# A change to a kernel

A Trainium2 kernel in raw Bass. Each change is traced through the code before it is run; then its result is given, and at the end why.

## The inputs

From the reference program:

~~~python
D_MODEL = 1024
BATCH = 1
SEQ = 256
DEPTH = 1
DEC_BATCH = 1
DEC_SEQ = 1024
PAST_LEN = 256
GRID_W = 64
HEAD_DIM = 64
D_A = 512
H_A = D_A // HEAD_DIM
D_B = 512
H_B = D_B // HEAD_DIM
R_DECAY = 64
R_ICLR = 64
R_GATE = 128
WIN_ROWS = 8
WIN_COLS = 16
D_FF = 2816
N_MOD = 6
D_IN = 3 * D_A + R_DECAY + R_ICLR + R_GATE + 3 * D_B + 2 * D_MODEL
EPS = 1e-6
GN_EPS = 64e-5
DECAY_SCALE = 0.606531
NEG_INF = -1e30
Q_BLOCK = 128
ATTN_SCALE = HEAD_DIM ** -0.5
kernel_name = "hybrid_rwkv7_natten_prefix_denoise_step"
_drawn_inputs = setup_inputs
def setup_inputs(seed: int = 0) -> dict:
    key = jax.random.key(seed)
    ks = jax.random.split(key, 31)
    nrm = lambda i, shape, scale=1.0: scale * jax.random.normal(ks[i], shape, jnp.float32)
    conv_center = jnp.array([0.0, 1.0, 0.0], jnp.float32)[None, :, None]
    return {
        'x_prompt': nrm(0, (BATCH, SEQ, D_MODEL)),
        'x_sample': nrm(1, (DEC_BATCH, DEC_SEQ, D_MODEL)),
        'c': nrm(2, (DEC_BATCH, D_MODEL)),
        'cache_k': nrm(3, (DEC_BATCH, DEPTH, H_B, PAST_LEN, HEAD_DIM)),
        'cache_v': nrm(4, (DEC_BATCH, DEPTH, H_B, PAST_LEN, HEAD_DIM)),
        'state_rwkv': nrm(5, (DEC_BATCH, DEPTH, 2, H_A, HEAD_DIM, HEAD_DIM), 0.5),
        'c_ctx': nrm(6, (D_MODEL,)),
        'norm1_g': 1.0 + nrm(7, (DEPTH, D_MODEL), 0.02),
        'norm2_g': 1.0 + nrm(8, (DEPTH, D_MODEL), 0.02),
        'w_ada': nrm(9, (DEPTH, D_MODEL, N_MOD * D_MODEL), 0.5 * D_MODEL ** -0.5),
        'b_ada': nrm(10, (DEPTH, N_MOD * D_MODEL), 0.01),
        'w_in': nrm(11, (DEPTH, D_MODEL, D_IN), D_MODEL ** -0.5),
        'conv_rkv': conv_center + nrm(12, (DEPTH, 3, 3 * D_A), 0.3),
        'decay_w0': nrm(13, (DEPTH, 2, D_A), 0.5),
        'decay_up': nrm(14, (DEPTH, 2, R_DECAY, D_A), 0.5 * R_DECAY ** -0.5),
        'iclr_a0': nrm(15, (DEPTH, 2, D_A), 0.5),
        'iclr_up': nrm(16, (DEPTH, 2, R_ICLR, D_A), 0.5 * R_ICLR ** -0.5),
        'gate_up': nrm(17, (DEPTH, R_GATE, D_A), R_GATE ** -0.5),
        'k_k': 0.85 + nrm(18, (DEPTH, D_A), 0.1),
        'k_a': 1.0 + nrm(19, (DEPTH, D_A), 0.1),
        'r_k': nrm(20, (DEPTH, H_A, HEAD_DIM), 0.5),
        'gn_w': 1.0 + nrm(21, (DEPTH, D_A), 0.02),
        'gn_b': nrm(22, (DEPTH, D_A), 0.01),
        'rel_bias': nrm(23, (DEPTH, H_B, 2 * WIN_ROWS - 1, 2 * WIN_COLS - 1), 0.5),
        'w_out_a': nrm(24, (DEPTH, D_A, D_MODEL), D_A ** -0.5),
        'w_out_b': nrm(25, (DEPTH, D_B, D_MODEL), D_B ** -0.5),
        'w_out': nrm(26, (DEPTH, D_MODEL, D_MODEL), D_MODEL ** -0.5),
        'w_ffn_up': nrm(27, (DEPTH, D_MODEL, 2 * D_FF), D_MODEL ** -0.5),
        'conv_ffn': conv_center + nrm(28, (DEPTH, 3, D_FF), 0.3),
        'w_ffn_down': nrm(29, (DEPTH, D_FF, D_MODEL), D_FF ** -0.5),
        'norm_f_g': 1.0 + nrm(30, (D_MODEL,), 0.02),
    }
def setup_inputs(seed=0):
    import zlib
    import numpy as np
    out = dict(_drawn_inputs(seed))
    spreads = {}
    factors = {'cache_k': 52.024,
     'cache_v': 43.92,
     'state_rwkv': 8.0,
     'norm2_g': 8.0,
     'k_k': 11.069,
     'gn_w': 33.308,
     'gn_b': 63.964,
     'rel_bias': 58.749,
     'norm_f_g': 2.749}
    for name, (base, spread) in spreads.items():
        noise = np.random.default_rng([zlib.crc32(name.encode()), seed]).standard_normal(out[name].shape)
        drawn = base * np.exp(spread * noise) if base else spread * noise
        out[name] = __import__('jax').numpy.asarray(drawn.astype(out[name].dtype))
    for name, factor in factors.items():
        out[name] = (out[name] * factor).astype(out[name].dtype)
    return out
~~~

## The kernel

This version passes the check below. Parts that the changes do not touch are left out, as marked.

~~~python
import concourse.bass as bass
from concourse import mybir
from concourse.alu_op_type import AluOpType as ALU
from contextlib import ExitStack, contextmanager
import numpy as np
F32 = mybir.dt.float32
F32R = mybir.dt.float32r
ACT = mybir.ActivationFunctionType
AX = mybir.AxisListType
P = 128
D = 1024
KB = D // P
CTX, LAT = 256, 1024
T = CTX + LAT
TB = T // P
HD = 64
NP = 4
# ... lines 18 to 22 left out
NDR = 2 * WIN_R - 1
NDC = 2 * WIN_C - 1
# ... lines 25 to 28 left out
C = 64
NC_CTX, NC = CTX // C, T // C
HB = C // 2
SEGS = [(0, 256), (256, 512), (768, 512)]
B_Q, B_K, B_V, B_GA, B_GB = 14, 18, 22, 26, 34
# ... lines 34 to 47 left out
        at, n = CONSTS[name]
# ... lines 49 to 60 left out
    before = [s < t, s > t]
# ... lines 62 to 75 left out
class Steps:
    def __init__(self, eng, sem):
        self.eng, self.sem, self.base, self.n = eng, sem, 0, 0
    def step(self, ins):
        ins.then_inc(self.sem, 1)
        self.n += 1
# ... lines 82 to 88 left out
        before = self.n
# ... lines 90 to 96 left out
def build(nc, dram):
    ctx = ExitStack()
    with ctx:
        def sem(name):
            return ctx.enter_context(nc.semaphore(name))
        WORDS = 53200
        MEMORY_AT = -(-nc.sbuf_base // 32) * 32
        placed = []
        PS = ctx.enter_context(nc.psum_tensor("PS", [P, 8, 512], F32))
# ... lines 106 to 115 left out
        class Space:
            def __init__(self, at):
                self.at = at
            def __call__(self, *dims, dtype=F32):
                v = view(self.at, *dims, dtype=dtype)
                self.at += int(np.prod(dims))
                return v
# ... lines 123 to 143 left out
        gram_mask = const("gram", NP, 2, 64)
        gram_far = const("gram_far", NP, 2, 64)
        near = const("near", 2, HB)
        eye = const("eye")
# ... lines 148 to 153 left out
        RING = WORDS - 6 * KB * P
# ... lines 155 to 163 left out
        LO_AT = AFTER_YB + 12 * T
        h_full = view(LO_AT, KB, T)
        hL = view(LO_AT, KB, T, dtype=F32R)
        UPPER = LO_AT + KB * T
# ... lines 168 to 235 left out
        def unit_keys(u):
# ... lines 237 to 239 left out
            src = [(vtok, 2 + r0 // 2 + b) for b in range(4)] if r0 % 2 == 0 else \
# ... lines 241 to 244 left out
        rkv = s3(12, T)
# ... lines 246 to 257 left out
        NX = 4 * NP
# ... lines 259 to 272 left out
        E = g3(2, NX, C)
        PX2 = g3(NX, C)
        MS = PX2
        KS = g3(NX, C)
        Bp = g3(NX, C)
        assert g3.at == LO_AT, (g3.at, LO_AT)
        g3 = Space(UPPER + T)
# ... lines 280 to 285 stand in the diff
        Bt, Kt = wk(2 * NP, C), wk(2 * NP, C)
        Vt = wk(2 * NP, C)
        Q = wk(2 * NP, C)
        FY = wk(2 * 2, NP, C)
# ... lines 290 to 301 stand in the diff
        A_, R_, B_, K_ = range(4)
        wk = Space(RING)
        SI = wk(2 * NP, C)
        S0 = wk(2 * NP, C)
        NUNIT = 2 * NC
        yb_kept = sem("yb_kept")
        w_in = [sem(f"w_in{s}") for s in range(2)]
        w_split, w_used = sem("w_split"), sem("w_used")
        TILES = [12] + list(range(4, 8)) + list(range(4)) + list(range(8, 12)) + [13] + list(range(B_GA, B_GA + 2 * KB))
        CONVS, XG, GATES = range(1, 13), 13, range(14, 30)
# ... lines 312 to 318 stand in the diff
        inv_back, inv_in = sem("inv_back"), sem("inv_in")
        kksq_ready, kksum_done, norm_ready, inv_ready, kk_ready = (
            sem(n) for n in ("kksq_ready", "kksum_done", "norm_ready", "inv_ready", "kk_ready"))
        code_done, sig_done, e_ready, exps_done, keys_ready = (
# ... lines 323 to 335 stand in the diff
        var_done, gn_done, gn_out, gate_done, ya_ready = (
            sem(n) for n in ("var_done", "gn_done", "gn_out", "gate_done", "ya_ready"))
        def chunk_at(d, i):
            if d == 0:
                return i * C
            return (NC_CTX - 1 - i) * C if i < NC_CTX else (NC_CTX + NC - 1 - i) * C
# ... lines 342 to 345 left out
        def halves(j, h):
            return slice(64 * h, 64 * h + 64), slice(64 * (h ^ j % 2), 64 * (h ^ j % 2) + 64)
        def two_banks(b, at=0):
            return PS[:, b:b + 2, at:at + NP * C].rearrange("p e (k t) -> p e k t", t=C)
        def by_parity(v):
            return v.rearrange("p (k e) t -> p e k t", e=2)
# ... lines 352 to 387 left out
        WF = WO + KB // 2
        NG = FB // 2
# ... lines 390 to 410 left out
        def _(sp):
# ... lines 412 to 433 left out
            def attention(i):
# ... lines 435 to 443 left out
                for hh in range(2):
                    rb = dram["rel"]
                    win = rb[bass.ds(i * (2 * NDR * NDC) + hh * NDR * NDC, 1)]
                    src = bass.AP(win.tensor, win.offset, [[1, 64], [NDC, NDR], [1, 64]])
# ... lines 448 to 472 left out
            kept = dram["rkv_kept"].rearrange("p (n t) -> p n t", t=T)
            def store_tile(t):
                if t in CONVS:
                    sp.wait_ge(conv_done, t)
                    dst = kept[:, TILES[t], :]
                else:
                    sp.wait_ge(z_out, t + 1)
                    dst = dram["sxg_kept"] if t == XG else dram["gates_kept"][t - GATES[0]]
                sp.dma_start(dst, stage[:, t % 2, :]).then_inc(stage_out[t % 2], 16)
            def load_keys(u):
# ... lines 483 to 486 left out
                for j in range(NP):
                    sp.dma_start(KS.rearrange("p (c j) t -> p j c t", j=NP)[:, j],
                                 kept[:, 4 + j, at:at + 4 * C].rearrange("p (c t) -> p c t", t=C)).then_inc(ks_in, 16)
            def load_reads(u):
# ... lines 491 to 494 left out
                for c in range(4):
                    sp.dma_start(RS[c // 2][:, c % 2 * NP:(c % 2 + 1) * NP, :], kept[:, 0:4, at + c * C:at + (c + 1) * C]).then_inc(rs_in, 16)
            def store_operands(u):
                _, d, at = window(u)
                sp.wait_ge(keys_ready, u + 1)
                for n, src in ((A_, E[:, 0]), (R_, E[:, 1]), (B_, Bp), (K_, SG[:, 0])):
                    sp.dma_start(dram["ops_kept"][d, :, at // C:at // C + 4, n * NP * C:(n + 1) * NP * C],
                                 src.rearrange("p (c j) t -> p c (j t)", j=NP)).then_inc(ops_out, 16)
            def store_blocks(u):
                b, d, _ = window(u)
                sp.wait_ge(ms_copied, u + 1)
                for q in range(4):
                    at = d * 64 + q * NX
                    sp.dma_start(dram["blocks_kept"][b, at:at + NX, :].rearrange("x (s t) -> s x t", t=HB),
                                 MS[HB * q:HB * q + HB, :, HB * (q % 2):HB * (q % 2) + HB]).then_inc(m_out, 16)
# ... lines 510 to 516 stand in the diff
                for d in range(2):
                    at = window(2 * b + d)[2] // C * NP * HB
# ... lines 519 to 527 stand in the diff
                    sp.wait_ge(gk_done, i)
                sp.wait_ge(ops_out, 128 * (i // 4 + 1))
                for d in range(2):
                    sp.dma_start(FX[:, 2 * d:2 * d + 2].rearrange("p a j t -> p (a j t)"),
                                 dram["ops_kept"][d, :, chunk_at(d, i) // C, 0:2 * NP * C]).then_inc(fx_in, 16)
            def load_keys_b(i):
                if i >= 1:
                    sp.wait_ge(bk_done, i)
                for d in range(2):
                    sp.dma_start(FBK[:, 2 * d:2 * d + 2].rearrange("p a j t -> p (a j t)"),
                                 dram["ops_kept"][d, :, chunk_at(d, i) // C, 2 * NP * C:4 * NP * C]).then_inc(fbk_in, 16)
            def load_values(i):
                if i >= 1:
                    sp.wait_ge(vt_done, i)
# ... lines 542 to 559 stand in the diff
                    if u >= 1:
                        store_operands(u - 1)
                    if u < NG_UNITS:
                        load_keys(u)
                if t - 1 in UNIT_SLOT:
                    load_reads((t - 1 - UNIT_SLOT[0]) // 2)
                if t + 3 < len(TILES):
                    load_tile((t + 3) % 2, w_in_block(TILES[t + 3]), t + 2)
                if t >= 2:
# ... lines 569 to 578 stand in the diff
                    load_grams(0)
                    load_keys_b(0)
                    load_values(0)
                if t == 29:
                    sp.wait_ge(w_split, len(TILES) - 1)
                    sp.dma_start(SI, dram["state"].rearrange("d j p k -> p (d j) k")).then_inc(state_in, 16)
            def load_mix(n, q):
                if n >= 1:
# ... lines 587 to 608 stand in the diff
            sp.wait_ge(rh_out, NC)
            sp.wait_ge(s_ready, NC)
            sp.dma_start(sxg, dram["sxg_kept"]).then_inc(gate_in, 16)
            sp.wait_ge(st_read, 2)
# ... lines 613 to 666 left out
        def _(pe):
            mm = pe.matmul
# ... lines 669 to 786 left out
            def products(b, lhs, rhs):
                for j in range(2 * NP):
                    ins = by_head(j, bank(b)[:, j, :], lhs[:, j, :], rhs[:, j, :])
                return ins
# ... lines 791 to 808 left out
            def near_gram(u):
                d = u % 2
                out = PS[:, 6:8, :].rearrange("p e (x t) -> p e x t", t=C)
                lhs, rhs = (Bp, E[:, 0]) if d == 0 else (E[:, 0], Bp)
# ... lines 813 to 883 left out
            Y_BANK, STATE_BANK, RHS_BANK, TURN_BANK = 0, 6, 2, 4
            def at_bank(b, j):
                return two_banks(b)[:, j % 2, j // 2, :]
            def outputs_of_state():
                for j in ODD + EVEN:
                    for h in range(2):
                        f, _ = halves(j, h)
                        ins = mm(at_bank(Y_BANK, j)[f], S[f, j, :], FY[f, 2 * (j // NP) + 1, j % NP, :], start=j < 2, stop=False,
# ... lines 892 to 906 stand in the diff
                    for j in range(2 * NP):
                        for h in range(2):
# ... lines 909 to 914 stand in the diff
                    for h in range(2):
                        f, t = halves(j, h)
                        ins = mm(at_bank(RHS_BANK, j)[t], FY[f, 2 * (j // NP), j % NP, :], S[f, j, :], start=j < 2, stop=False,
                                 skip_group_check=True)
                return ins
            def rhs_of_values(group):
                for j in group:
                    for h in range(2):
                        _, t = halves(j, h)
                        ins = mm(at_bank(RHS_BANK, j)[t], GK[t, 0, j, :], Vt[t, j, :], start=False, stop=True, skip_group_check=True)
                return ins
            def hold(*waits):
# ... lines 927 to 933 stand in the diff
                hold((fx_in, loads), (fbk_in, loads))
                gram(0, 2).then_inc(gb_done, 1)
                if not first:
                    hold((u_out, i), (ys_done, i))
                    outputs_of_tokens().then_inc(y_done, 1)
                    state_update().then_inc(st_done, 1)
                    hold((vt_out, i))
                gram(1, 4).then_inc(gk_done, 1)
                if not first:
# ... lines 943 to 954 stand in the diff
                rhs_of_values(EVEN)
                hold((rh_begun, after))
                rhs_of_values(ODD).then_inc(rh_done, 1)
                hold((bk_out, after))
                outputs_of_state().then_inc(ys_done, 1)
            pe.wait_ge(z_out, len(TILES))
# ... lines 961 to 976 stand in the diff
            pe.wait_ge(u_out, NC)
            pe.wait_ge(ys_done, NC)
# ... lines 979 to 981 left out
            pe.wait_ge(s_ready, NC)
            pe.wait_ge(rh_out, NC)
            for j in range(NP):
                if j >= 1:
                    pe.wait_ge(yc_ready, 3 * j)
                for g, (t0, n) in enumerate(SEGS):
                    mm(PS[:, g, 0:n], same, ya[:, j, t0:t0 + n], start=True, stop=True).then_inc(mean_done, 1)
# ... lines 989 to 991 left out
                for g, (t0, n) in enumerate(SEGS):
                    mm(PS[:, 3 + g, 0:n], same, kTr[:, j, t0:t0 + n], start=True, stop=True).then_inc(mean_done, 1)
# ... lines 994 to 1017 left out
            def first(n):
# ... lines 1019 to 1106 left out
            def ffn_down(i, slots):
                tile, _ = down_at(i)
                last = isinstance(i, int) and i == NG
# ... lines 1110 to 1154 left out
        def _(act):
# ... lines 1156 to 1178 left out
            def attention(i):
                for g, (t0, n) in enumerate(SEGS):
                    act.wait_ge(proj_done, i * PROJ + 1 + g + 1)
                    src = PS[:, g, 0:n].rearrange("p (u t) -> p u t", t=64)
                    dst = qbd[:, t0 // 64:(t0 + n) // 64, :]
# ... lines 1184 to 1335 left out
            def flat(v):
                return v.rearrange("p j n -> p (j n)")
            def act_u(n):
                act.wait_ge(u_done, n + 1)
                act.activation(flat(U), PS[:, 6, :], ACT.Copy).then_inc(u_out, 1)
            def keep_grams(i):
                act.wait_ge(fx_in, 32 * (i + 1))
                if i >= 1:
                    act.wait_ge(ys_done, i)
                act.activation(FY, FX, ACT.Copy).then_inc(fy_ready, 1)
            def act_pair(i):
# ... lines 1347 to 1349 left out
                if i == 0:
                    act.wait_ge(st_turned, 1)
                    act.activation(flat(S0), PS[:, 6, :], ACT.Copy).then_inc(st_read, 1)
                act.wait_ge(bk_done, i + 1)
                if i >= 1:
                    act.wait_ge(st_done, i)
                A.step(act.activation(by_parity(Bt), two_banks(0), ACT.Copy))
                act.activation(by_parity(Kt), two_banks(0, NP * C), ACT.Copy).then_inc(bk_out, 1)
# ... lines 1358 to 1364 stand in the diff
            for i in range(NC):
                act_pair(i)
            act_u(NC - 1)
            act.wait_ge(st_turned, 2)
            act.activation(flat(SI), PS[:, 6, :], ACT.Copy).then_inc(st_read, 1)
# ... lines 1370 to 1375 left out
            for g, (t0, n) in enumerate(SEGS):
                act.wait_ge(inv_back, g + 1)
                act.activation(norm8b[0:8, t0:t0 + n], PS[0:8, g, 0:n], ACT.Copy).then_inc(inv_in, 1)
            def first(n):
                return isinstance(n, int) and n == 0
            for k in range(KB):
                act.wait_ge(mix_ready, k + 1)
                act.activation(mixH[:, k, :], mix[:, k, :], ACT.Copy).then_inc(mix_rounded, 1)
# ... lines 1384 to 1396 left out
            def ffn_values(i, odd, slot):
                f = i * 2 + odd
                _, used = up_at(i, odd)
                act.wait_ge(w_used, used + 1)
                if not first(i):
                    act.wait_ge(uconv_ready, f - 1)
                for g, (t0, m) in enumerate(SEGS):
                    at = t0 + (1 if g == 0 else 2)
                    ins = act.activation(upad[:, odd, at:at + m], PS[:, g, 0:m], ACT.Copy)
                    if g < 2:
                        A.step(ins)
                    else:
                        ins.then_inc(u_copied, 1)
                act.wait_ge(uconv_ready, f + 1)
# ... lines 1411 to 1417 stand in the diff
                for i, even_slot in ((j * 2 + 1, 2), (j * 2 + 2, 1)):
                    ffn_values(i, 0, even_slot)
# ... lines 1420 to 1432 left out
        def _(dve):
            V = Steps(dve, dve_steps)
            stt, tt, ts = dve.scalar_tensor_tensor, dve.tensor_tensor, dve.tensor_scalar
# ... lines 1436 to 1438 left out
            tt(silu, cond_sig, cond_raw, ALU.mult).then_inc(cond_ready, 1)
# ... lines 1440 to 1477 left out
            def attention(i):
# ... lines 1479 to 1499 left out
                for t in range(NU + 3):
# ... lines 1501 to 1524 left out
                    if t >= 3:
                        u = t - 3
                        dve.wait_ge(o_done, i * NU + u + 2)
                        for h in range(2):
                            dst = ybT[:, bass.ds(i, 1), u * 64:(u + 1) * 64].rearrange("p a t -> p (a t)")
# ... lines 1530 to 1561 left out
            def flat(v):
                return v.rearrange("p j n -> p (j n)")
# ... lines 1564 to 1579 left out
            def unit_keys(u):
# ... lines 1581 to 1596 left out
                for n in range(2):
                    part = E[:, 1, n * NX // 2:(n + 1) * NX // 2, :]
                    ins = tt(part, RS[n], part, ALU.mult)
                    if n == 0:
                        V.step(ins)
                    else:
                        ins.then_inc(keys_ready, 1)
# ... lines 1604 to 1610 stand in the diff
                for p in rows:
                    n = HB - p
                    tmp = X_TMP[:, 0:p * n].rearrange("p (s t) -> p s t", t=n)
                    V.link(tt(tmp, M32[:, 0:p, p:p + 1].to_broadcast([P, p, n]), X32[:, p:p + 1, p:HB].to_broadcast([P, p, n]), ALU.mult))
                    V.link(tt(X32[:, 0:p, p:HB], X32[:, 0:p, p:HB], tmp, ALU.add))
            def end_solve():
                dve.tensor_copy(M32, X32.rearrange("p s t -> p t s")).then_inc(solve_done, 1)
            ROWS_BACK = list(range(HB - 1, 0, -1))
            dve.wait_ge(yb_kept, 16)
            V.link(ts(ka_rest, par("k_a"), -1.0, 1.0, ALU.mult, ALU.add))
            for t in range(1, len(TILES) + 1):
# ... lines 1622 to 1625 left out
                if t - 1 in UNIT_SLOT:
                    if t - 1 == UNIT_SLOT[0]:
                        dve.wait_ge(cleared, 3)
                    unit_sums((t - 1 - UNIT_SLOT[0]) // 2)
                if t - 1 in CONVS:
# ... lines 1631 to 1637 stand in the diff
                    if t == SOLVE_SLOT[b][1]:
                        solve(ROWS_BACK[15:])
                        end_solve()
# ... lines 1641 to 1654 stand in the diff
                    at = chunk_at(d, n)
                    yc = by_parity(ya[:, :, at:at + C])
                    tt(yc, yc, two_banks(0)[:, :, 2 * d:2 * d + 2, :], ALU.add).then_inc(y_out, 1)
            def dve_state(n):
# ... lines 1659 to 1661 left out
                last = S if n != NC_CTX - 1 else S_KEPT
                ends = [PEND[:, 2 * (n // 4) + d, (n % 4 if d == 0 else 3 - n % 4) * NP:(n % 4 if d == 0 else 3 - n % 4) * NP + NP] for d in range(2)]
                for d in range(2):
# ... lines 1665 to 1667 left out
                    else:
                        ins.then_inc(s_ready, 1)
                if last is S_KEPT:
                    V.settle()
                    dve.wait_ge(st_read, 1)
# ... lines 1673 to 1702 stand in the diff
                    dve.wait_ge(mean_done, 6 * j + g + 1)
                    stt(ya[:, j, t0:t0 + n], PS[:, g, 0:n], -1.0 / HD, ya[:, j, t0:t0 + n], ALU.mult, ALU.add) \
                        .then_inc(yc_ready, 1)
                for g, (t0, n) in enumerate(SEGS):
                    dve.wait_ge(mean_done, 6 * j + g + 4)
                    tt(vT[:, j, t0:t0 + n], PS[:, 3 + g, 0:n], vT[:, j, t0:t0 + n], ALU.mult).then_inc(bonus_out, 1)
# ... lines 1709 to 1713 left out
            for j in range(NP):
# ... lines 1715 to 1720 left out
                for g, (t0, n) in enumerate(SEGS):
                    dve.wait_ge(gate_done, 3 * j + g + 1)
                    tt(ya[:, j, t0:t0 + n], ya[:, j, t0:t0 + n], PS[:, 3 + g, 0:n], ALU.mult).then_inc(ya_ready, 1)
# ... lines 1724 to 1777 left out
            def ffn_values(i, odd, slot):
# ... lines 1779 to 1791 left out
                dve.wait_ge(w_used, used + 2)
# ... lines 1793 to 1798 left out
            def ffn_adds(i):
                _, used = down_at(i)
                for n in range(KB):
                    dve.wait_ge(w_used, used + (n + 1))
                    if n == 0 and not (isinstance(i, int) and i == 1):
                        dve.wait_ge(down_out, (i - 1) * KB)
                    for g, (t0, m) in enumerate(SEGS):
# ... lines 1806 to 1808 left out
                        if g < 2:
                            V.step(ins)
                        else:
                            ins.then_inc(down_out, 1)
            def ffn_turn(i, even_slot):
# ... lines 1814 to 1820 stand in the diff
            ffn_turn(2, 1)
            with V.loop(1, (NG - 1) // 2, 52) as j:
                ffn_turn(j * 2 + 1, 2)
# ... lines 1824 to 1827 left out
            for b in range(TB):
# ... lines 1829 to 1833 left out
                stt(y_tok[:, b % 4, :], banks, tstat[:, 1, b:b + 1], gain_f, ALU.mult, ALU.mult).then_inc(y_ready, 1)
        @block.gpsimd
        def _(pool):
            G = Steps(pool, pool_steps)
# ... lines 1838 to 1846 left out
            def split_tile(s, loads, used, src=None):
                src = raw[s] if src is None else src
                pool.wait_ge(w_in[0 if src is raw[0] else 1], loads * 16)
                if used is not None:
                    pool.wait_ge(w_used, used)
                G.link(pool.tensor_tensor(hi[s], src, ones_tile, ALU.mult))
                pool.tensor_tensor(lo[s], src, hi[s], ALU.subtract).then_inc(w_split, 1)
# ... lines 1854 to 1857 left out
            pool.memset(zpad[:, :, :], 0.0).then_inc(cleared, 1)
            pool.memset(RESET, 1.0).then_inc(cleared, 1)
            pool.wait_ge(cleared, 2)
            pool.memset(RESET.rearrange("p (j t) -> p j t", t=C)[:, :, 0:1], 0.0).then_inc(cleared, 1)
# ... lines 1862 to 1872 stand in the diff
            for n in range(KB):
                m = n + 2
# ... lines 1875 to 1880 left out
                else:
                    pool.wait_ge(x1sq_added, n)
                    pool.tensor_tensor(x1sq_sum, x1sq_sum, x1sq, ALU.add).then_inc(x1sq_added, 1)
            pool.wait_ge(ms_done, 1)
            pool.memset(upad[:, :, :], 0.0).then_inc(cleared, 1)
            def split_up(i, odd):
                _, used = up_at(i, odd)
                turn = WF + 1 + odd if isinstance(i, int) and i == 0 else i * 3 + (WF + 2 * odd)
# ... lines 1889 to 1896 left out
            def split_down(i, slots=(0, 1)):
                _, used = down_at(i)
                turn = i * 3 + (WF if isinstance(i, int) and i == NG else WF + 1)
# ... lines 1900 to 1919 left out
def kernel(**inputs):
# ... lines 1921 to 1923 left out
    one = {k: a[k][0] for k in ("w_ada", "b_ada", "w_in", "conv_rkv", "decay_w0", "decay_up", "iclr_a0", "iclr_up",
                                "gate_up", "k_k", "k_a", "r_k", "gn_w", "gn_b", "rel_bias", "w_out_a", "w_out_b",
                                "w_out", "w_ffn_up", "conv_ffn", "w_ffn_down", "norm1_g", "norm2_g")}
    def blocks(w):
# ... lines 1928 to 1933 left out
        at, n = PARAMS[name]
# ... lines 1935 to 1947 left out
    ins = {
        "consts": constants(),
        "params": params,
        "x": np.concatenate([a["x_prompt"][0], a["x_sample"][0]]).reshape(TB, P, D),
        "w_ada": one["w_ada"].T.reshape(48, P, D),
        "cond": np.concatenate([a["c_ctx"], a["c"][0]]).reshape(1, 2 * D),
# ... lines 1954 to 1969 left out
    arrays, dram = {}, {}
    for name, v in ins.items():
        arrays[f"in_{name}"] = np.ascontiguousarray(v)
        dram[name] = nc.dram_tensor(f"in_{name}", v.shape, mybir.dt.from_np(v.dtype), kind="ExternalInput").ap()
    for name, shape in outs.items():
        dram[name] = nc.dram_tensor(f"out_{name}", shape, F32, kind="ExternalOutput").ap()
    dram["start"] = nc.dram_tensor("start", (1, 64), F32).ap()
    dram["sxg_kept"] = nc.dram_tensor("sxg_kept", (P, T), F32).ap()
    dram["rkv_kept"] = nc.dram_tensor("rkv_kept", (P, 12 * T), F32).ap()
    dram["gates_kept"] = nc.dram_tensor("gates_kept", (2 * KB, P, T), F32).ap()
    dram["ops_kept"] = nc.dram_tensor("ops_kept", (2, P, NC, 4 * NP * C), F32).ap()
    dram["blocks_kept"] = nc.dram_tensor("blocks_kept", (NC // 4, P, HB * HB), F32).ap()
    dram["solved_kept"] = nc.dram_tensor("solved_kept", (2, P, 2, NC * NP * HB), F32).ap()
    dram["yb_kept"] = nc.dram_tensor("yb_kept", (P, NP * T), F32).ap()
# ... lines 1984 to 1990 left out
~~~

## The check

Each version is built for the chip and then run in the instruction-level simulator with its race detector on. The run must end, and the outputs must be finite and agree with the reference within bounds. A version can fail by a data race, a semaphore race, a deadlock, NaN or inf, wrong values, a read of memory that it has not written, or a refusal by the build. The simulator fills memory that was never written with NaN and refuses most reads of bytes that still belong to an earlier tile. The race detector takes semaphore waits and drains, with what follows from them, as order. Queue order serves between TensorE's matmuls and transposes, except in the row-tile case below; on another engine it does not order a compute instruction's write after an earlier compute instruction's read, whatever the distance. It also counts as data races, when nothing orders them, two engines on one PSUM bank and 32-partition quadrant, reads included; two matmuls from different row tiles of one tiling mode into one bank and quadrant; and two Pool instructions in which different Q7 cores both read or both write the same 16 partitions, the cores being counted from each operand's start partition. A wait on an engine's compute instruction covers its earlier compute instructions. Most reads of SBUF or PSUM bytes last written under another tensor's name are refused, padding included.

## Change 1, to the kernel above

~~~diff
--- before.py
+++ after.py
@@ -280,6 +280,11 @@
         codes = g3(2, NP * P)
         RESET = g3(NX * C // 2)
         assert g3.at + NX * C // 2 <= RING
+        wk = Space(UPPER + T)
+        S = wk(2 * NP, C)
+        solved = [wk(2, 2 * NP, HB)]
+        DX = wk(2, 2 * NP, C)
+        assert wk.at <= RING
         wk = Space(FREE)
         GB = wk(2, 2 * NP, C)
         GK = wk(2, 2 * NP, C)
@@ -290,12 +295,9 @@
         Z = wk(2 * NP, C)
         RH, U = wk(2 * NP, C), wk(2 * NP, C)
         S_KEPT = wk(2 * NP, C)
+        solved_1 = wk(2, 2 * NP, HB)
         assert wk.at <= FREE + KB * T, wk.at
-        wk = Space(UPPER + T)
-        S = wk(2 * NP, C)
-        wk.at += 2 * NP * C
-        DX = wk(2, 2 * NP, C)
-        assert wk.at <= RING
+        solved.append(solved_1)
         wk = Space(FREE + KB * T)
         FX, FBK, FV = wk(2 * 2, NP, C), wk(2 * 2, NP, C), wk(2 * NP, C)
         assert wk.at <= FREE + KB * T + 2 * ZP
@@ -312,7 +314,8 @@
         NG_UNITS = 2 * NC // 4
         UNIT_SLOT = [9 + 2 * u for u in range(NG_UNITS)]
         NBATCH = NC // 4
-        SOLVE_SLOT = [(15 + 4 * b, 17 + 4 * b) for b in range(NBATCH - 1)]
+        SOLVE_SLOT = [(15 + 4 * b, 17 + 4 * b) for b in range(NBATCH - 2)]
+        SOLVE_FROM, SOLVED_BY = (0, 8), (7, 15)
         gate_in, state_in, cleared = sem("gate_in"), sem("state_in"), sem("cleared")
         w_round, z_out, conv_done = sem("w_round"), sem("z_out"), sem("conv_done")
         stage_out = [sem(f"stage_out{s}") for s in range(2)]
@@ -323,13 +326,14 @@
             sem(n) for n in ("code_done", "sig_done", "e_ready", "exps_done", "keys_ready"))
         ks_in, rs_in, ops_out, near_done, ms_copied, m_out, m_in, solve_done, solved_out = (
             sem(n) for n in ("ks_in", "rs_in", "ops_out", "near_done", "ms_copied", "m_out", "m_in", "solve_done", "solved_out"))
-        fx_in, fbk_in, fv_in, dx_in, fy_ready = (sem(n) for n in ("fx_in", "fbk_in", "fv_in", "dx_in", "fy_ready"))
+        fx_in, fbk_in, fv_in, solved_in, fy_ready = (sem(n) for n in ("fx_in", "fbk_in", "fv_in", "solved_in", "fy_ready"))
         gb_done, gk_done, far_out, gb_out, gk_out = (sem(n) for n in ("gb_done", "gk_done", "far_out", "gb_out", "gk_out"))
         vt_done, vt_out, bk_done, bk_out = (sem(n) for n in ("vt_done", "vt_out", "bk_done", "bk_out"))
         lz_done, lz_ready, q_done, q_out = (sem(n) for n in ("lz_done", "lz_ready", "q_done", "q_out"))
         rh_done, rh_out, u_done, u_out, y_done, y_out, st_done, s_ready = (
             sem(n) for n in ("rh_done", "rh_out", "u_done", "u_out", "y_done", "y_out", "st_done", "s_ready"))
         st_turned, st_read, fin_stored = (sem(n) for n in ("st_turned", "st_read", "fin_stored"))
+        dx_ready = sem("dx_ready")
         rh_begun, ys_done = sem("rh_begun"), sem("ys_done")
         bonus_ready, mean_done, yc_ready, bonus_out, ysq_ready = (
             sem(n) for n in ("bonus_ready", "mean_done", "yc_ready", "bonus_out", "ysq_ready"))
@@ -510,7 +514,7 @@
             def load_blocks(b):
                 sp.wait_ge(m_out, 2 * 64 * (b + 1))
                 if b >= 1:
-                    sp.wait_ge(solved_out, 256 * b)
+                    sp.wait_ge(solved_out, 512 * b)
                 sp.dma_start(M32.rearrange("p s t -> p (s t)"), dram["blocks_kept"][b]).then_inc(m_in, 16)
             def store_solved(b):
                 sp.wait_ge(solve_done, b + 1)
@@ -519,9 +523,10 @@
                     for kind in range(2):
                         src = X32 if kind == d else M32
                         for q in range(4):
-                            dst = dram["solved_kept"][d, HB * q:HB * q + HB, kind, at:at + NX * HB]
-                            sp.dma_start(dst.rearrange("s (x t) -> x s t", t=HB), src[d * 64 + q * NX:d * 64 + (q + 1) * NX]) \
-                                .then_inc(solved_out, 16)
+                            for e in range(2):
+                                row = HB * (q if kind == 1 or e == 0 else q ^ 2)
+                                dst = dram["solved_kept"][d, row:row + HB, kind, at:at + NX * HB].rearrange("s (x e t) -> e x s t", e=2, t=HB)
+                                sp.dma_start(dst[e], src[d * 64 + q * NX + e:d * 64 + (q + 1) * NX:2]).then_inc(solved_out, 16)
             def load_grams(i):
                 if i >= 1:
                     sp.wait_ge(fy_ready, i)
@@ -542,18 +547,19 @@
                 for d in range(2):
                     sp.dma_start(FV[:, d * NP:(d + 1) * NP, :], kept[:, 8:12, chunk_at(d, i):chunk_at(d, i) + C]).then_inc(fv_in, 16)
             def load_solved(i):
+                if i == 0:
+                    sp.wait_ge(code_done, 2 * NG_UNITS)
+                elif i == 1:
+                    sp.wait_ge(w_used, len(TILES))
+                else:
+                    sp.wait_ge(dx_ready, i - 1)
+                sp.wait_ge(solved_out, 512 * (i // 4 + 1))
                 if i >= 1:
-                    sp.wait_ge(q_done, i)
-                else:
-                    sp.wait_ge(cleared, 4)
-                sp.wait_ge(solved_out, 256 * (i // 4 + 1))
+                    sp.wait_ge(solved_in, 32 * i)
                 for d in range(2):
-                    n = chunk_at(d, i) // C
-                    for q in range(4):
-                        dst = DX[HB * q:HB * q + HB, :, d * NP:(d + 1) * NP, HB * (q % 2):HB * (q % 2) + HB]
-                        for kind in range(2):
-                            sp.dma_start(dst[:, kind], dram["solved_kept"][d, HB * q:HB * q + HB, kind, n * NP * HB:(n + 1) * NP * HB]
-                                         .rearrange("s (j t) -> s j t", t=HB)).then_inc(dx_in, 16)
+                    n = chunk_at(d, i) // C * NP * HB
+                    sp.dma_start(solved[i % 2][:, :, d * NP:(d + 1) * NP, :].rearrange("p k j t -> p k (j t)"),
+                                 dram["solved_kept"][d, :, :, n:n + NP * HB]).then_inc(solved_in, 16)
             for t in range(len(TILES) + 1):
                 if t in UNIT_SLOT or t == UNIT_SLOT[-1] + 2:
                     u = (t - UNIT_SLOT[0]) // 2
@@ -569,10 +575,12 @@
                     store_tile(t - 1)
                 if t - 2 in UNIT_SLOT:
                     store_blocks((t - 2 - UNIT_SLOT[0]) // 2)
-                for b in range(NBATCH - 1):
+                for b in range(NBATCH - 2):
                     if t == SOLVE_SLOT[b][1] + 1:
                         store_solved(b)
-                if t - 3 in UNIT_SLOT and (t - 3 - UNIT_SLOT[0]) // 2 % 2 == 1:
+                if t == 30:
+                    load_solved(0)
+                if t - 3 in UNIT_SLOT and t < 30 and (t - 3 - UNIT_SLOT[0]) // 2 % 2 == 1:
                     load_blocks((t - 3 - UNIT_SLOT[0]) // 4)
                 if t == 24:
                     sp.wait_ge(conv_done, 12)
@@ -587,22 +595,22 @@
                     sp.wait_ge(mix_mm, 2 * n - 1 + q)
                 sp.dma_start(raw[q][:, 0:NP, :].rearrange("p k n -> p (k n)"),
                              dram[("w_oa", "w_ob")[q]][n]).then_inc(w_in[q], 16)
-            load_solved(0)
             for i in range(1, NC):
+                load_solved(i)
                 load_grams(i)
                 load_keys_b(i)
                 load_values(i)
-                load_solved(i)
                 if i == 1:
                     sp.wait_ge(stage_out[0], 14 * 16)
                     sp.wait_ge(stage_out[1], 15 * 16)
                     sp.wait_ge(w_split, len(TILES))
                     load_mix(0, 1)
-                if i in (3, 5, 7):
-                    n = (i - 3) // 2
-                    sp.dma_start(rkv[:, 4 * n:4 * n + 4, :], kept[:, 4 * n:4 * n + 4, :]).then_inc(state_in, 16)
-                if i == 9:
-                    store_solved(NBATCH - 1)
+                if 2 <= i < 14:
+                    sp.dma_start(rkv[:, i - 2, :], kept[:, i - 2, :]).then_inc(state_in, 16)
+                if i in SOLVED_BY:
+                    store_solved(NBATCH - 2 + SOLVED_BY.index(i))
+                    if i == SOLVED_BY[0]:
+                        load_blocks(NBATCH - 1)
             sp.wait_ge(w_used, len(TILES))
             sp.dma_start(gate_w, dram["gate_up"]).then_inc(gate_in, 16)
             sp.wait_ge(y_out, NUNIT)
@@ -892,15 +900,16 @@
                                  skip_group_check=True)
                 return ins
             def outputs_of_tokens():
-                def one(j):
-                    for lhs, rhs in ((U[:, j, :], GB[:, 1, j, :]), (Vt[:, j, :], GK[:, 1, j, :])):
-                        for h in range(2):
-                            f, t = halves(j, h)
-                            ins = mm(at_bank(Y_BANK, j)[f], lhs[t], rhs[t], start=False, stop=True, skip_group_check=True)
+                def one(j, n):
+                    lhs, rhs = ((U[:, j, :], GB[:, 1, j, :]), (Vt[:, j, :], GK[:, 1, j, :]))[n]
+                    for h in range(2):
+                        f, t = halves(j, h)
+                        ins = mm(at_bank(Y_BANK, j)[f], lhs[t], rhs[t], start=False, stop=True, skip_group_check=True)
                     return ins
                 for j, k in zip(ODD, EVEN):
-                    one(k)
-                    ins = one(j)
+                    for n in range(2):
+                        one(k, n)
+                        ins = one(j, n)
                 return ins
             def state_update():
                 for lhs, rhs, first in ((Bt, U, True), (Kt, Vt, False)):
@@ -909,6 +918,18 @@
                             f, t = halves(j, h)
                             ins = mm(at_bank(STATE_BANK, j)[f], lhs[t, j, :], rhs[t, j, :], start=first and j < 2, stop=not first,
                                      skip_group_check=True)
+                return ins
+            def joined():
+                for j in range(2 * NP):
+                    for h in range(2):
+                        f, t = halves(j, h)
+                        ins = mm(at_bank(STATE_BANK, j)[f], GB[t, 0, j, :], DX[t, 1, j, :], start=True, stop=True)
+                return ins
+            def inverse():
+                for j in range(2 * NP):
+                    for h in range(2):
+                        f, t = halves(j, h)
+                        ins = mm(at_bank(STATE_BANK, j)[t], Z[f, j, :], DX[f, 0, j, :], start=True, stop=True)
                 return ins
             def rhs_of_state():
                 for j in range(2 * NP):
@@ -927,7 +948,7 @@
                 pe.wait_ge(consts_in, 48)
                 for sem, value in waits:
                     pe.wait_ge(sem, value)
-            def turn(i, after, twice, loads, blocks, first=False):
+            def turn(i, after, twice, loads, first=False):
                 if not first:
                     hold((rh_out, i), (q_out, i))
                     products(6, Q, RH).then_inc(u_done, 1)
@@ -943,12 +964,14 @@
                     hold((y_out, twice), (fy_ready, i))
                 to_tokens(Y_BANK, 0, lambda j: FBK[:, 2 * (j // NP), j % NP, :])
                 to_tokens(Y_BANK, NP * C, lambda j: FBK[:, 2 * (j // NP) + 1, j % NP, :]).then_inc(bk_done, 1)
-                hold((far_out, after), (s_ready, after), (dx_in, blocks))
-                products(7, GB[:, 0], DX[:, 1]).then_inc(lz_done, 1)
+                hold((far_out, after), (s_ready, after), (dx_ready, after))
+                if first:
+                    pe.wait_ge(st_read, 1)
+                joined().then_inc(lz_done, 1)
                 hold((gk_out, after), (fv_in, loads))
                 to_tokens(TURN_BANK, 0, lambda j: FV[:, j, :]).then_inc(vt_done, 1)
                 hold((lz_ready, after))
-                products(7, Z, DX[:, 0]).then_inc(q_done, 1)
+                inverse().then_inc(q_done, 1)
                 hold((gb_out, after), (fy_ready, after))
                 rhs_of_state().then_inc(rh_begun, 1)
                 hold((vt_out, after))
@@ -961,16 +984,14 @@
             pe.wait_ge(ms_copied, NG_UNITS)
             pe.wait_ge(state_in, 32)
             state_turned(6, lambda j: SI[:, j, :]).then_inc(st_turned, 1)
-            turn(0, 1, 0, 32, 256, first=True)
-            pe.wait_ge(st_read, 1)
+            turn(0, 1, 0, 32, first=True)
             with ExitStack() as counts:
-                after, twice, loads, blocks = (counts.enter_context(pe.register(n)) for n in ("after", "twice", "loads", "blocks"))
+                after, twice, loads = (counts.enter_context(pe.register(n)) for n in ("after", "twice", "loads"))
                 with pe.Fori(1, NC) as i:
                     pe.reg_add(after, i, 1)
                     pe.reg_add(twice, i, i)
                     pe.reg_mul(loads, after, 32)
-                    pe.reg_mul(blocks, after, 256)
-                    turn(i, after, twice, loads, blocks)
+                    turn(i, after, twice, loads)
             pe.wait_ge(rh_out, NC)
             pe.wait_ge(q_out, NC)
             products(6, Q, RH).then_inc(u_done, 1)
@@ -1358,7 +1379,7 @@
                 act.wait_ge(vt_done, i + 1)
                 act.activation(by_parity(Vt), two_banks(4), ACT.Copy).then_inc(vt_out, 1)
                 act.wait_ge(q_done, i + 1)
-                act.activation(flat(Q), PS[:, 7, :], ACT.Copy).then_inc(q_out, 1)
+                act.activation(by_parity(Q), two_banks(6), ACT.Copy).then_inc(q_out, 1)
                 act.wait_ge(rh_done, i + 1)
                 act.activation(by_parity(RH), two_banks(2), ACT.Copy).then_inc(rh_out, 1)
             act.wait_ge(w_used, len(TILES))
@@ -1411,7 +1432,7 @@
                 act.activation(uconv[odd][:, 0:T], uconv[odd][:, 0:T], ACT.Gelu_apprx_tanh).then_inc(gelu_ready, 1)
                 act.wait_ge(fact_ready, f + 1)
                 act.activation(factH[:, slot, :], fact[:, slot, :], ACT.Copy).then_inc(fact_rounded, 1)
-            act.wait_ge(cleared, 6)
+            act.wait_ge(cleared, 5)
             ffn_values(0, 0, 1)
             ffn_values(0, 1, 0)
             with A.loop(0, (NG - 1) // 2, 8) as j:
@@ -1604,7 +1625,7 @@
             def begin_solve(b):
                 dve.wait_ge(m_in, 16 * (b + 1))
                 if b >= 1:
-                    dve.wait_ge(solved_out, 256 * b)
+                    dve.wait_ge(solved_out, 512 * b)
                 V.link(dve.memset(X32, 0.0))
                 V.link(dve.memset(X32.rearrange("p s t -> p (s t)")[:, 0:HB * HB:HB + 1], 1.0))
             def solve(rows):
@@ -1631,7 +1652,7 @@
                     conv(t - 1)
                 if t - 1 in UNIT_SLOT:
                     unit_keys((t - 1 - UNIT_SLOT[0]) // 2)
-                for b in range(NBATCH - 1):
+                for b in range(NBATCH - 2):
                     if t == SOLVE_SLOT[b][0]:
                         begin_solve(b)
                         solve(ROWS_BACK[0:15])
@@ -1641,14 +1662,22 @@
             dve.wait_ge(code_done, 2 * NG_UNITS)
             dve.memset(S, 0.0).then_inc(s_ready, 1)
             dve.wait_ge(s_ready, 1)
-            def mask_gram(b, dst, mask, a, last):
+            def mask_one(b, dst, mask, a, done):
                 for e in range(2):
                     ins = tt(dst[:, a, e:2 * NP:2, :], PS[:, b + e, :].rearrange("p (k a t) -> p k a t", a=2, t=C)[:, :, a, :],
                              mask[:, :, a, :], ALU.mult)
-                    if e == 0 or last is None:
+                    if e == 0:
                         V.step(ins)
                     else:
-                        ins.then_inc(last, 1)
+                        ins.then_inc(done, 1)
+            def mask_both(b, dst, mask, done):
+                for e in range(2):
+                    ins = tt(dst[:, :, e:2 * NP:2, :].rearrange("p a k t -> p k a t"),
+                             PS[:, b + e, :].rearrange("p (k a t) -> p k a t", a=2, t=C), mask, ALU.mult)
+                    if e == 0:
+                        V.step(ins)
+                    else:
+                        ins.then_inc(done, 1)
             def dve_y(n):
                 dve.wait_ge(y_done, n + 1)
                 for d in range(2):
@@ -1673,30 +1702,30 @@
                     dve.tensor_copy(S, S0).then_inc(s_ready, 1)
             def dve_pair(i):
                 dve.wait_ge(gb_done, i + 1)
-                mask_gram(2, GB, gram_far, 0, far_out)
+                mask_one(2, GB, gram_far, 0, far_out)
                 if i >= 1:
                     dve_y(i - 1)
                     dve_state(i - 1)
-                mask_gram(2, GB, gram_far, 1, gb_out)
                 dve.wait_ge(gk_done, i + 1)
-                mask_gram(4, GK, gram_mask, 0, None)
-                mask_gram(4, GK, gram_mask, 1, gk_out)
+                mask_both(4, GK, gram_mask, gk_out)
                 dve.wait_ge(lz_done, i + 1)
-                tt(Z, PS[:, 7, :].rearrange("p (j t) -> p j t", t=C), eye.unsqueeze(1).to_broadcast([P, 2 * NP, C]),
-                   ALU.add).then_inc(lz_ready, 1)
+                tt(by_parity(Z), two_banks(6), eye.unsqueeze(1).unsqueeze(1).to_broadcast([P, 2, NP, C]), ALU.add).then_inc(lz_ready, 1)
+                mask_one(2, GB, gram_far, 1, gb_out)
                 dve.wait_ge(s_ready, i + 1)
-            dve.wait_ge(cleared, 5)
+            dve.wait_ge(cleared, 4)
             for i in range(NC):
                 dve_pair(i)
-                if i < 8:
-                    if i == 0:
-                        begin_solve(NBATCH - 1)
-                    solve(ROWS_BACK[4 * i:4 * i + 4])
-                    if i == 7:
-                        end_solve()
+                for n in range(2):
+                    at = 5 * (i - SOLVE_FROM[n])
+                    if 0 <= at < HB:
+                        if at == 0:
+                            begin_solve(NBATCH - 2 + n)
+                        solve(ROWS_BACK[at:at + 5])
+                        if at + 5 >= HB - 1:
+                            end_solve()
             dve_y(NC - 1)
             dve.wait_ge(y_out, NUNIT)
-            dve.wait_ge(state_in, 80)
+            dve.wait_ge(state_in, 32 + 12 * 16)
             for j in range(NP):
                 stt(kTr[:, j, :], kTr[:, j, :], par("r_k", j), rT[:, j, :], ALU.mult, ALU.mult).then_inc(bonus_ready, 1)
                 for g, (t0, n) in enumerate(SEGS):
@@ -1814,7 +1843,7 @@
                 ffn_values(i, 0, even_slot)
                 ffn_adds(i)
                 ffn_values(i, 1, 0)
-            dve.wait_ge(cleared, 6)
+            dve.wait_ge(cleared, 5)
             ffn_values(0, 0, 1)
             ffn_values(0, 1, 0)
             ffn_turn(1, 2)
@@ -1862,11 +1891,24 @@
             for t in range(2, len(TILES)):
                 pool.wait_ge(w_round, t - 1)
                 pool.tensor_tensor(lo[t % 2], raw[t % 2], hi[t % 2], ALU.subtract).then_inc(w_split, 1)
+            def expand(i):
+                pool.wait_ge(solved_in, 32 * (i + 1))
+                if i >= 1:
+                    pool.wait_ge(q_done, i)
+                for kind in (1, 0):
+                    ins = pool.tensor_tensor(DX[:, kind].rearrange("p j (b t) -> p j b t", t=HB),
+                                             solved[i % 2][:, kind].unsqueeze(2).to_broadcast([P, 2 * NP, 2, HB]),
+                                             near.unsqueeze(1).to_broadcast([P, 2 * NP, 2, HB]), ALU.mult)
+                    if kind == 1:
+                        G.step(ins)
+                    else:
+                        ins.then_inc(dx_ready, 1)
             pool.wait_ge(keys_ready, NG_UNITS)
-            pool.wait_ge(code_done, 2 * NG_UNITS)
-            pool.memset(DX, 0.0).then_inc(cleared, 1)
+            expand(0)
             pool.wait_ge(w_used, len(TILES))
             pool.memset(ya[:, :, :], 0.0).then_inc(cleared, 1)
+            for i in range(1, NC):
+                expand(i)
             pool.wait_ge(gate_done, 3 * NP)
             for n in range(2):
                 split_tile(n, WO + 1, WO_TILE + n - 1)
~~~

### Trace

1. Hunks, in order.
 - Allocation: S stays at UPPER+T; `solved[0]` fills the old 512-word gap; DX keeps its address. `solved_1` joins FREE after S_KEPT.
 - SOLVE_SLOT keeps 3 batches; batch 3 moves into the scan, where batch 4 already was (`SOLVE_FROM`, `SOLVED_BY`).
 - Semaphores: dx_in becomes solved_in, and dx_ready is new. solved_out counts 512 per batch.
 - SP: store_solved splits by parity e; load_solved loads compact blocks; load_blocks(4) moves; the rkv loads become 12 single tiles.
 - PE: outputs_of_tokens is reordered; joined and inverse use banks 6 and 7; the register `blocks` goes.
 - ACT reads Q from two banks; DVE masks are regrouped and Z reads two banks; Pool gains `expand`; cleared counts drop by one.

2. Space. S is 8*64=512 words, solved[0] is 2*8*32=512, and DX is 1024, so the end is unchanged. FREE holds GB 1024, GK 1024, Bt+Kt 1024, Vt 512, Q 512, FY 1024, Z 512, RH+U 1024 and S_KEPT 512, which is 7168; with solved_1 it is 7680, against 10240. Both asserts hold.

3. Solve schedule. NBATCH=5. Slots (15,17), (19,21), (23,25) store at t=18, 22, 26. load_blocks runs at t=14, 18, 22, 26 for b=0..3, and `t < 30` drops the one at t=30. At t=26, store_solved(2) is issued before load_blocks(3), whose wait is 1536. On DVE, b=3 has at=0,5,..,30 for i=0..6; at i=6, 35>=31 calls end_solve. b=4 runs i=8..14. SP stores b=3 at i=7 and then calls load_blocks(4) (solved_out 2048, m_out 640); begin_solve(4) at i=8 waits for m_in 80 and 2048. SP stores b=4 at i=15; load_solved(16) waits for 2560. Each store makes 2*2*4*2=32 DMAs, giving 512. The counts match.

4. Could SP and DVE block each other at i=7? SP waits for solve_done 4, set after dve_pair(6), which needs loads only up to 6; those are already issued. At i=15 it needs pair 14. There is no cycle.

5. Removing load_blocks(4) from t=30 also removes an early m_out 640 wait. rkv loads begin at i=2, and E, MS, KS, Bp (2048+1024+1024+1024=5120 words) end at LO_AT. If rkv ends there too, they cover its tiles 8 to 11, now loaded at i=10..13. MS lies in tiles 9 and 10, loaded at i=11 and 12, after the m_out 640 wait at i=7. The E and Bp stores had an ops_out wait of only 256 when all v tiles loaded at i=7; now it is 384 or more. The writes move later. Only tile 0 moves earlier, i=3 to i=2; who used its bytes is not printed, though keys_ready 10 precedes it. M32 and X32 were live while all three old loads ran, so they appear to lie outside rkv.

6. Solved ring. load_solved(0) waits for code_done 20, after store_operands(9) waited for keys_ready 10. load_solved(1) waits for w_used 30, as FREE requires. load_solved(2) waits for dx_ready 1, so expand(0) has finished reading solved[0]; i=3 waits for dx_ready 2. `sp.wait_ge(solved_in, 32 * i)` keeps increments of two loads apart, so a partial load cannot fill the count.

7. DX. expand(i) waits for solved_in 32(i+1) and q_done i; q_done i means inverse(i-1) has finished with DX. turn(i) waits for dx_ready i+1, incremented by the kind 0 instruction, which covers the kind 1 one before it. The two Pool writes are disjoint and have matching partitions. Operands are [P,8,2,32] in SBUF, legal for Pool. Every DX byte is written by expand before use, so losing the memset leaves no hole.

8. Is `near` the right mask? Its contents are left out. Its shape (2, HB) fits a block selector per 32 partitions, exactly what the old destination slice `HB * (q % 2)` did. The values remain unseen.

9. Layout. joined has rows t, output f: GB[t], DX[t,1]. inverse has rows f, output t: Z[f], DX[f,0]. So kind 0 must sit at f, which for odd j is the other half. The store uses `q ^ 2` for e=1 and kind 0; q%2 is kept, so near selects the same column block. x=(c,j) with NP=4 gives parity e. `src[...+e:...:2]` takes 8 partitions through dim 0, and dst[e] is [8,32,32]. Q lands at t, where RH is. The algebra is kept.

10. Row tiles. In bank 6 (even j), row half equals output half. In bank 7 (odd j), both new functions use the opposite half, as state_update does. products(6) writes bank 6 straight. No bank and quadrant meets two row tiles there. Each new matmul is a closed start/stop product, so clearing bits over the bank harms no open sum; the Trainium skill's PSUM page clears bits and not data.

11. Bank users. State in 6/7 is read by DVE before s_ready i+1, which joined waits for. At i=0 ACT reads bank 6 for S0; the new `pe.wait_ge(st_read, 1)` covers it. Z is read before lz_ready, Q before q_out, and U before u_out. The late gb mask reads banks 2/3; rhs_of_state waits for gb_out.

12. DVE order: far, y, state, gk, Z, gb. PE order: gram 0, tokens, state, gram 1, joined, turn (needs gk_out), inverse (lz_ready), then gb_out. No cycle. GB[:,1] is rewritten after lz_done i+1, past outputs_of_tokens(i-1). GK is rewritten after gk_done i+1, likewise later. mask_both has k,a,t on all three operands and one PSUM input.

13. outputs_of_tokens alternates banks 0 and 1; each region still gets U then V, and the last instruction still carries y_done.

14. Counts. cleared: zpad 1, RESET 2 and 3, ya 4, upad 5; the waits of 4 and 5 agree. state_in is 32+192=224. PE's state_in 32 wait precedes any rkv load, since SP at i=2 needs fy_ready 2.

15. solved_1 takes FREE bytes idle during the scan. gate_w is loaded right after the SP loop; its address is not printed, so an overlap cannot be tested.

16. Weighing: no printed line gives a fault. The riskiest access is the new joined/inverse pair in banks 6 and 7, closed by the s_ready, st_read, q_out and u_out waits; the remaining doubts are the near values and unseen aliases. The forecast is a pass.

Verdict before the run: it passes the check (chance of passing: 77 in 100).

### Result

The version passed the check. It also gave the right result on a Trainium2 chip.

## Why change 1 passed

A near version failed with a semaphore race:

~~~text
SemaphoreRace: Pool (I-13038) waits for semaphore $186 solved_in >= 32, which can be met by SP (I-763) (incremented it to 16), SP (I-764) (incremented it to 32) and also by SP (I-767) (incremented it to 48), SP (I-768) (incremented it to 64): on hardware the wait may pass after either.
~~~

From that version to this one:

~~~diff
--- before.py
+++ after.py
@@ -555,4 +555,6 @@
                     sp.wait_ge(dx_ready, i - 1)
                 sp.wait_ge(solved_out, 512 * (i // 4 + 1))
+                if i >= 1:
+                    sp.wait_ge(solved_in, 32 * i)
                 for d in range(2):
                     n = chunk_at(d, i) // C * NP * HB
@@ -964,4 +966,6 @@
                 to_tokens(Y_BANK, NP * C, lambda j: FBK[:, 2 * (j // NP) + 1, j % NP, :]).then_inc(bk_done, 1)
                 hold((far_out, after), (s_ready, after), (dx_ready, after))
+                if first:
+                    pe.wait_ge(st_read, 1)
                 joined().then_inc(lz_done, 1)
                 hold((gk_out, after), (fv_in, loads))
@@ -982,5 +986,4 @@
             state_turned(6, lambda j: SI[:, j, :]).then_inc(st_turned, 1)
             turn(0, 1, 0, 32, first=True)
-            pe.wait_ge(st_read, 1)
             with ExitStack() as counts:
                 after, twice, loads = (counts.enter_context(pe.register(n)) for n in ("after", "twice", "loads"))
~~~

The easiest place to break was the count on `solved_in`. Each `load_solved(i)` adds 32 by two DMAs, and `expand(i)` waits for `32 * (i + 1)`. The DMA page says that two DMAs in flight on one semaphore can fill a count before the earlier one has landed.

The other waits do not prevent that. Load 1 waits for `w_used` and `solved_out`, neither of which shows that load 0 arrived. From load 2 on, `dx_ready, i - 1` proves only that load i-2 was consumed; load i-1 may still be in flight. The line that closes it is `sp.wait_ge(solved_in, 32 * i)`.

The near version lacked it. Its message has the Pool wait for 32 met by I-763 and I-764 or also by I-767 and I-768: likely loads 0 and 1.

The near diff also moves `pe.wait_ge(st_read, 1)` ahead of the first `joined()`. That product now writes bank 6, which ACT reads into S0. Its hold on `far_out`, `s_ready` and `dx_ready` does not wait for that read. With the wait after `turn(0, ...)`, a bank conflict or lost state was possible.

The trace in hindsight. The forecast was right. Step 6 decided it: the `solved_in` wait keeps two loads apart. Step 11 closed the other near fault, ACT's read of bank 6 for S0, by the moved `st_read` wait. The recounts agree: 512 per batch, 7680 of 10240 words, `state_in` 224, `cleared` 4 and 5, tiles 9 and 10 for MS.

Steps 5 (place of rkv, M32 and X32), 8 (contents of `near`), 10 (how `products` orients its row tiles through `by_head`) and 15 (idle bytes, `gate_w`) rested on lines left out. The pass and the right chip result settle that the values of `near` serve; the race-checked run showed no fault from the unseen aliases or row tiles.

To carry over. When a load becomes double-buffered but keeps one DMA semaphore, check that load i is issued only after load i-1 has reached its full count; proof that the slot's old data was consumed is not enough. When a product moves to another PSUM bank, check that its first write waits for that bank's earlier reader.
